# A change to a kernel

A Trainium2 kernel in raw Bass. Each change is traced through the code before it is run; then its result is given, and at the end why.

## The inputs

From the reference program:

~~~python
D_MODEL = 1024
BATCH = 1
SEQ = 512
DEPTH = 1
DEC_BATCH = 8
DEC_SEQ = 1
PAST_LEN = 2048
PAGE_SIZE = 128
HEAD_DIM = 64
N_HEADS = 8
N_KV_HEADS = 2
GROUP = N_HEADS // N_KV_HEADS
ATTN_WIDTH = N_HEADS * HEAD_DIM
KV_WIDTH = N_KV_HEADS * HEAD_DIM
POOL_WIDTH = D_MODEL - ATTN_WIDTH
POOL_WINDOWS = (2, 4, 8, 16)
POOL_GROUP = POOL_WIDTH // len(POOL_WINDOWS)
POOL_BUF = max(POOL_WINDOWS) - 1
IN_WIDTH = ATTN_WIDTH + 2 * KV_WIDTH + POOL_WIDTH
WINDOW = 128
ATTN_BLOCK = 128
N_BUCKETS = 32
MAX_EXACT = 16
REL_MAX_DIST = 128
N_EXPERTS = 32
TOP_K = 4
D_FF = D_MODEL
SWIGLU_LIMIT = 7.0
SWIGLU_ALPHA = 1.702
MOE_BLOCK = 128
EPS = 1e-6
NEG_INF = -1e30
kernel_name = "hybrid_swa_pool_moe_adaln_step"
_drawn_inputs = setup_inputs
def setup_inputs(seed: int = 0) -> dict:
    key = jax.random.key(seed)
    ks = jax.random.split(key, 26)
    def nrm(k, shape, scale):
        return jax.random.normal(k, shape, jnp.float32) * scale
    W_BUF = min(WINDOW, PAST_LEN)
    D = D_MODEL
    return {
        'x_prompt': nrm(ks[0], (BATCH, SEQ, D), 1.0),
        'x_sample': nrm(ks[1], (DEC_BATCH, DEC_SEQ, D), 1.0),
        'cache_k': nrm(ks[2], (DEPTH, DEC_BATCH, W_BUF, N_KV_HEADS, HEAD_DIM), 1.0),
        'cache_v': nrm(ks[3], (DEPTH, DEC_BATCH, W_BUF, N_KV_HEADS, HEAD_DIM), 1.0),
        'state_pool': nrm(ks[4], (DEPTH, DEC_BATCH, POOL_BUF, POOL_WIDTH), 1.0),
        'c_prompt': nrm(ks[5], (BATCH, D), 1.0),
        'c_sample': nrm(ks[6], (DEC_BATCH, D), 1.0),
        'rel_bias': nrm(ks[7], (N_BUCKETS, N_HEADS), 0.5),
        'norm_mix': 1.0 + nrm(ks[8], (DEPTH, D), 0.1),
        'w_ada': nrm(ks[9], (DEPTH, D, 6 * D), D ** -0.5),
        'b_ada': nrm(ks[10], (DEPTH, 6 * D), 0.02),
        'w_in': nrm(ks[11], (DEPTH, D, IN_WIDTH), D ** -0.5),
        'q_norm': 1.0 + nrm(ks[12], (DEPTH, HEAD_DIM), 0.1),
        'k_norm': 1.0 + nrm(ks[13], (DEPTH, HEAD_DIM), 0.1),
        'sinks': nrm(ks[14], (DEPTH, N_HEADS), 1.0),
        'w_pool': nrm(ks[15], (DEPTH, len(POOL_WINDOWS), POOL_GROUP, POOL_GROUP), POOL_GROUP ** -0.5),
        'pool_scale': 0.5 + nrm(ks[16], (DEPTH, POOL_WIDTH), 0.1),
        'w_out': nrm(ks[17], (DEPTH, D, D), D ** -0.5),
        'norm_ffn': 1.0 + nrm(ks[18], (DEPTH, D), 0.1),
        'w_router': nrm(ks[19], (DEPTH, D, N_EXPERTS), D ** -0.5),
        'b_router': nrm(ks[20], (DEPTH, N_EXPERTS), 0.01),
        'w1': nrm(ks[21], (DEPTH, N_EXPERTS, D, 2 * D_FF), D ** -0.5),
        'b1': nrm(ks[22], (DEPTH, N_EXPERTS, 2 * D_FF), 0.01),
        'w2': nrm(ks[23], (DEPTH, N_EXPERTS, D_FF, D), D_FF ** -0.5),
        'b2': nrm(ks[24], (DEPTH, N_EXPERTS, D), 0.01),
    }
def setup_inputs(seed=0):
    import zlib
    import numpy as np
    out = dict(_drawn_inputs(seed))
    spreads = {}
    factors = {'b1': 8.0, 'b2': 8.0}
    for name, (base, spread) in spreads.items():
        noise = np.random.default_rng([zlib.crc32(name.encode()), seed]).standard_normal(out[name].shape)
        drawn = base * np.exp(spread * noise) if base else spread * noise
        out[name] = __import__('jax').numpy.asarray(drawn.astype(out[name].dtype))
    for name, factor in factors.items():
        out[name] = (out[name] * factor).astype(out[name].dtype)
    return out
~~~

## The kernel

This version passes the check below. Parts that the changes do not touch are left out, as marked.

~~~python
from contextlib import ExitStack
import numpy as np
import concourse.bass as bass
from concourse import mybir
from concourse.alu_op_type import AluOpType as ALU
ACT = mybir.ActivationFunctionType
AX_X = mybir.AxisListType.X
F32, F32R, BF16, I32, U32 = (mybir.dt.float32, mybir.dt.float32r, mybir.dt.bfloat16, mybir.dt.int32,
                             mybir.dt.uint32)
P = 128
D = 1024
SEQ, NS = 512, 8
TOK = SEQ + NS
# ... lines 14 to 18 left out
NE, TOPK, DFF = 32, 4, 1024
LIMIT, ALPHA, EPS, NEG = 7.0, 1.702, 1e-6, -1e30
TP = SEQ // P
TT = TP + 1
ROWS = [P] * TP + [NS]
TURN = [0, 1, 2, TP, 3]
KC = D // P
LINE = 3 * P - 1
UNITS, W1_UNITS = 12, 8
BIAS_BUFS = 3
RING = 13
ADA_SLOTS, ADA_MORE = 3, 3
ORDER = "CCBBCBDDADDBBCCDADCBDDADCBCBCBDD"
PINNED = 2
SPLIT = "AB"
CAP = {"A": 256, "B": 128, "C": 64, "D": 32}
ROWS_PER = {"A": 1, "B": 1, "C": 2, "D": 4}
HALVES = {"A": 4, "B": 2, "C": 1, "D": 1}
RANKED = list(range(PINNED)) + sorted(range(PINNED, NE), key=lambda p: "ABCD".index(ORDER[p]))
RANK_CAP = [CAP[ORDER[p]] for p in RANKED]
EXTRAS = 24
FAR = 4096
C_KEY, C_RANK, C_NO, C_SLOT = 0, NE, 2 * NE, 3 * NE
N_ROWS = 3 * NE + 256
# ... lines 43 to 48 left out
HB = counted([HALVES[c] for c in ORDER])
SB = counted([HALVES[c] if c in SPLIT else 0 for c in ORDER])
BB = counted([2 if c == "A" else 1 for c in ORDER])
GATHERED = [16 * sum(2 if c == "A" else 1 for c in ORDER[p % 2:p + 1:2]) for p in range(NE)]
def pe_order():
    units = []
# ... lines 55 to 61 stand in the diff
EARLY = [(1, u) for u in range(1, 5)]
LOADS = [(0, u) for u in range(UNITS)] + [unit for unit in pe_order() if unit[0] and unit not in EARLY]
FREED = [unit for unit in pe_order() if unit not in EARLY]
SLOT = {unit: n for n, unit in enumerate(LOADS[:RING])}
for after, unit in zip(FREED, LOADS[RING:]):
    SLOT[unit] = SLOT[after]
ALL_USED = NE * UNITS
SPLIT_UNITS = [unit for unit in pe_order() if ORDER[unit[0]] in SPLIT]
NTH = {unit: n for n, unit in enumerate(SPLIT_UNITS)}
HI = 4
def unit_dmas(p, u):
    return 2 if u < W1_UNITS and ORDER[p] == "A" else 1
def arrivals():
    total, at = [0] * RING, {}
    for unit in LOADS:
        total[SLOT[unit]] += 16 * unit_dmas(*unit)
# ... lines 78 to 83 stand in the diff
    return o["y_prompt"][0, t * P:(t + 1) * P, :] if t < TP else o["y_sample"].rearrange("b t d -> (b t) d")
class Record:
    pass
def build(nc, i, o):
    m = Record()
    m.i, m.o = i, o
    with ExitStack() as ctx:
        def sem(name):
            return ctx.enter_context(nc.semaphore(name))
        m.sem = sem
        def dram(name, shape, dt):
            return nc.dram_tensor(name, shape, dt).ap()
        base = (nc.sbuf_base + 63) // 64 * 64
        size = {F32: 4, F32R: 4, BF16: 2, I32: 4, U32: 4}
        def at(name, shape, dt, offset):
            return nc.alloc_sbuf_tensor_at(name, shape, dt, offset=offset)
        kept = [base]
        def small(name, shape, dt=F32):
# ... lines 102 to 108 stand in the diff
        m.found = small("found", [P, NE, TT, 5], BF16)
        m.cnt = small("cnt", [P, NE])
# ... lines 111 to 138 left out
        def ot(name, shape, dt=F32):
            t = at(name, shape, dt, over[0])
            over[0] += (int(np.prod(shape[1:])) * size[dt] + 31) // 32 * 32
            assert over[0] <= kept_end
            return t
        raw0 = (kept_end + 63) // 64 * 64
        SLOT_B = 2048 * 4
# ... lines 146 to 155 left out
        m.sp = at("sp", [NS * BUF, PW], F32, s3 + 2048)
# ... lines 157 to 231 left out
        e_at = [raw0 + RING * SLOT_B]
        def et(name, shape, dt=F32):
            t = at(name, shape, dt, e_at[0])
            e_at[0] += (int(np.prod(shape[1:])) * size[dt] + 31) // 32 * 32
            return t
# ... lines 237 to 239 left out
        m.ost = et("ost", [P, D])
        m.bt = et("bt", [12, BIAS_BUFS, 512], F32R)
        e_at[0] = max(e_at[0], H0 + 45696)
        m.sel = et("sel_sb", [12, 9, P], F32R)
        m.sel_row = et("sel_row", [12, 6], F32R)
        m.rows = et("rows_sb", [P, N_ROWS])
        m.offs = et("offs_sb", [P, 3])
        assert e_at[0] <= r0
        x0 = e_at[0]
# ... lines 249 to 252 left out
        aT0 = e_at[0]
        hi0, xTl0, aTl0 = raw0 + RING * SLOT_B, x0 + 3 * KC * P * 4, aT0 + 2 * KC * P * 4
# ... lines 255 to 264 left out
        m.slot_raw = ot("slot_raw", [P, 2])
        m.slot_tok = ot("slot_tok", [P, 6, 2], I32)
        m.slot_gate = ot("slot_gate", [P, 6, 2])
# ... lines 268 to 270 left out
        m.part = ot("part", [P, NE])
# ... lines 272 to 274 left out
        m.zero_e = ot("zero_e", [P, NE])
        m.ex = ot("ex", [P, NE])
        m.base = ot("base", [P, EXTRAS])
        m.eid = ot("eid", [P, NE + EXTRAS + 1], I32)
        m.warm = ot("warm", [P, 1])
# ... lines 280 to 291 stand in the diff
        m.modd = dram("modd", [4, 9, D], F32)
        m.bd = dram("bd", [NE, 12, 512], F32R)
        m.raw_in = [sem(f"raw_in{u}") for u in range(RING)]
        m.early_in = sem("early_in")
        m.x1_out, m.x1_last = sem("x1_out"), sem("x1_last")
# ... lines 297 to 300 left out
def head(nc, m):
    i, o, bank, sem = m.i, m.o, m.bank, m.sem
# ... lines 303 to 449 left out
    def tok(t):
        return slice(t * P, t * P + ROWS[t])
# ... lines 452 to 471 left out
    with nc.Block() as block:
        @block.sync
        def _(sp):
# ... lines 475 to 479 left out
            def load_ada(n):
                c, half = n // 2, n % 2
# ... lines 482 to 559 left out
        def _(gp):
            gp.memset(m.ident[:], 0.0).then_inc(s.pad_ready, 1)
            gp.wait_ge(s.pad_ready, 1)
            gp.affine_select(out=m.ident[:], in_=m.ident[:], compare_op=ALU.not_equal, fill=1.0, base=0,
                             pattern=[[-1, P]], channel_multiplier=1).then_inc(s.ident_ready, 1)
# ... lines 565 to 610 left out
            rows = m.bd.rearrange("e (s l) c -> e s l c", l=2)
# ... lines 612 to 662 left out
            gp.affine_select(out=m.tri[:], in_=m.tri[:], compare_op=ALU.is_ge, fill=0.0, base=0,
                             pattern=[[1, P]], channel_multiplier=-1).then_inc(s.r_init, 1)
            gp.wait_ge(s.r_init, 3)
            gp.iota(m.iota_e[:], pattern=[[1, NE]], base=0, channel_multiplier=0,
                    allow_small_or_imprecise_dtypes=True).then_inc(s.r_init, 1)
            gp.wait_ge(s.r_init, 4)
            gp.iota(m.tok_no[:], pattern=[[0, TT]], base=0, channel_multiplier=1,
                    allow_small_or_imprecise_dtypes=True).then_inc(s.r_init, 1)
# ... lines 671 to 894 left out
        def _(v):
# ... lines 896 to 1113 left out
            def place():
# ... lines 1115 to 1122 left out
            def mixed(t):
# ... lines 1124 to 1132 left out
                for a in range(parts):
                    cs = slice(D // parts * a, D // parts * (a + 1))
                    out = bank[4 + 2 * (t % 2) + a][0:R, :] if t < TP else bank[3][32 * a:32 * a + R, 256:512]
                    done = v.tensor_tensor(m.h2[0:R, n % 2, cs], out, gm[0:R, cs], ALU.mult)
# ... lines 1137 to 1172 left out
        def _(pe):
# ... lines 1174 to 1182 left out
            def ada(n):
                c, half = n // 2, n % 2
# ... lines 1185 to 1296 left out
            def score(t, banks=range(4)):
# ... lines 1298 to 1300 left out
                for j in banks:
# ... lines 1302 to 1310 left out
                    half = slice(64 * odd, 64 * odd + 64)
# ... lines 1312 to 1499 left out
def experts(nc, m):
    bank, i, o = m.bank, m.i, m.o
    sem = m.sem
    unit_used, gu_free = sem("unit_used"), sem("gu_free")
    gmin_ready, silu_ready, act_ready = sem("gmin_ready"), sem("silu_ready"), sem("act_ready")
    ta_tr, a_ev, tx_tr, x_ev = sem("ta_tr"), sem("a_ev"), sem("tx_tr"), sem("x_ev")
    al_done, xl_done, mid_used, hi_done, lo_done = (sem(n) for n in ("al_done", "xl_done", "mid_used", "hi_done",
                                                                     "lo_done"))
    idx_step = sem("idx_step")
    xg_in = [sem("xg_in_even"), sem("xg_in_odd")]
    idx_ready, pc_ready = sem("idx_ready"), sem("pc_ready")
    oh_ready, i_done = sem("oh_ready"), sem("i_done")
    bias_in = [sem(f"b12_in{n}") for n in range(BIAS_BUFS)]
    bias_used, out_ev, scat_done = sem("b12_used"), sem("out_ev"), sem("scat_done")
# ... lines 1514 to 1528 stand in the diff
        extra = eng.value_load(m.eid[0:1, NE + EXTRAS:NE + EXTRAS + 1], min_val=0, max_val=EXTRAS)
        with eng.Fori(0, EXTRAS // 4) as four:
            with eng.If(four * 4 < extra):
                with eng.Fori(0, 4) as q:
                    with eng.If(four * 4 + q < extra):
# ... lines 1534 to 1550 left out
    def out_rows(p, b):
        c = ORDER[p]
        if p == NE - 1:
            return m.gu[:, 1, 0:D // ROWS_PER[c]]
        if b:
            return m.gu[:, 1:3, :].rearrange("p a n -> p (a n)")
        return m.ost[:, 0:D // ROWS_PER[c]]
# ... lines 1558 to 1564 left out
    with nc.Block() as block:
        @block.sync
        def _(sp):
            m.load_unit(sp, 1, *EARLY[1])
            sp.wait_ge(m.x1_last, 2 * 16)
# ... lines 1570 to 1572 left out
            for n in range(UNITS + 1, len(LOADS)):
# ... lines 1574 to 1576 left out
                if p >= PINNED and not u:
                    e[p] = sp.value_load(m.eid[0:1, p:p + 1], min_val=0, max_val=NE - 1)
# ... lines 1579 to 1614 stand in the diff
            def load_bias(e, buf):
                gp.dma_start(m.bt[:, buf, :], m.bd[ds(e), :, :].rearrange("e r c -> (e r) c")).then_inc(bias_in[buf], 16)
# ... lines 1617 to 1633 left out
            def gather(p):
# ... lines 1635 to 1638 left out
                if p >= 2:
                    gp.wait_ge(tx_tr, HB[p - 1])
                for b in range(blocks(ORDER[p])):
                    gp.indirect_dma_start(m.xg[p % 2][:, b, 0:D // n], None, h2d_of[n],
                                          bass.IndirectOffsetOnAxis(ap=m.slot_tok[:, p % 6, b:b + 1], axis=0),
                                          bounds_check=limit[n], oob_is_err=False).then_inc(xg_in[p % 2], 16)
            def scatter(p):
                n = ROWS_PER[ORDER[p]]
                for b in range(blocks(ORDER[p])):
                    k = BB[p] + b
                    gp.wait_ge(out_ev, k + 1)
                    if k:
                        gp.wait_ge(scat_done, 16 * k)
                    gp.indirect_dma_start(yd_of[n],
                                          bass.IndirectOffsetOnAxis(ap=m.slot_tok[:, p % 6, b:b + 1], axis=0),
                                          out_rows(p, b), None, bounds_check=limit[n], oob_is_err=False,
                                          compute_op=ALU.add).then_inc(scat_done, 16)
# ... lines 1656 to 1667 left out
                pick_static(p)
            gp.wait_ge(xg_init, 3)
# ... lines 1670 to 1679 stand in the diff
                gp.sem_inc(gathers, 1)
                load_bias(e, 0)
                gp.wait_ge(i_done, x + (NE + 1))
                gp.tensor_copy(m.bcol[:], m.base[:, ds(x)]).then_inc(pc_ready, 1)
                copy_columns(e, 0)
                gp.wait_ge(idx_ready, x + (NE + 1))
                gp.wait_ge(tx_tr, x * 2 + HB[NE])
                gp.sem_inc(gathers, 1)
# ... lines 1688 to 1705 stand in the diff
                k, n = x_place(c, g)
                to = (m.xTh if split else m.xT)[buf]
                act.wait_ge(tx_tr, before + g + 1)
                nc.scalar.copy(to[:, k:k + n, :].rearrange("p k n -> p (k n)"), bank[6][:, 0:n * P]).then_inc(x_ev, 1)
            def take_act(c, h, before, split):
                k, n = act_place(c, h)
                to = m.aTh if split else m.aT
                act.wait_ge(ta_tr, before + h + 1)
                nc.scalar.activation(to[:, k:k + n, :].rearrange("p k n -> p (k n)"), bank[7][:, 0:n * P],
                                     ACT.Copy, scale=1.0 / ALPHA).then_inc(a_ev, 1)
            def swish(c, h, before):
                gate = gate_up(c, h)[2]
                act.wait_ge(gmin_ready, before + h + 1)
                nc.scalar.activation(gate, gate, ACT.Silu, scale=ALPHA).then_inc(silu_ready, 1)
            def gated(p):
                if p < 0:
                    return
                c = ORDER[p]
                act.wait_ge(unit_used, USED[p, UNITS - 1])
                for b in range(blocks(c)):
                    k = BB[p] + b
                    if k and not b and p < NE - 1:
                        act.wait_ge(scat_done, 16 * k)
                    outs = out_banks(c, b)
                    for n, src in enumerate(outs):
                        w = src.shape[-1]
                        done = nc.scalar.activation(out_rows(p, b)[:, n * w:(n + 1) * w], src, ACT.Copy,
                                                    scale=m.slot_gate[:, p % 6, b:b + 1])
                    done.then_inc(out_ev, 1)
            high_count = [0]
            def high_to(place):
                while high_count[0] < len(SPLIT_UNITS) and USED[SPLIT_UNITS[high_count[0]]] <= place:
                    n = high_count[0]
                    slot = SLOT[SPLIT_UNITS[n]]
                    act.wait_ge(m.raw_in[slot], ARRIVED[SPLIT_UNITS[n]])
                    for h in range(2):
                        if not n + h:
                            act.wait_ge(unit_used, USED[EARLY[-1]])
                        if n >= 2:
                            act.wait_ge(*((unit_used, USED[SPLIT_UNITS[n - 2]]) if h else (mid_used, n - 1)))
# ... lines 1746 to 1751 left out
            def last_act(p, n):
                if p >= 0:
                    c = ORDER[p]
                    h = (2 if c == "A" else 0) + n
                    if h < HALVES[c]:
                        take_act(c, h, HB[p], c in SPLIT)
# ... lines 1758 to 1760 left out
            for p in range(NE):
                c = ORDER[p]
                if c == "A":
# ... lines 1764 to 1775 left out
                    take_act(c, 1, HB[p], True)
                    high_to(USED[p, 6] + 2)
                    static_x(p + 1, 0)
                    high_to(USED[p, 7] + 2)
# ... lines 1780 to 1785 stand in the diff
                last_act(p - 1, 1)
                for g in range(4):
                    high_to(USED[p, 4 + g] + 2)
                    static_x(p + 1, g)
                for h in range(HALVES[c]):
                    swish(c, h, HB[p])
                if p:
                    high_to(USED[p - 1, UNITS - 1] + 2)
                    gated(p - 1)
            last_act(NE - 1, 0)
            last_act(NE - 1, 1)
            gated(NE - 1)
            def one(x):
                for g in range(2):
                    take_x("B", g, 0, x * 2 + HB[NE], False)
                for h in range(2):
                    swish("B", h, x * 2 + HB[NE])
# ... lines 1803 to 1813 stand in the diff
        def _(v):
            steps = [0]
            def step(ins):
                ins.then_inc(rank_step, 1)
# ... lines 1818 to 1821 left out
            def one_hot(p):
# ... lines 1823 to 1831 left out
                if parts == 1:
                    v.tensor_tensor(m.oh[:, :, 0:n], at.unsqueeze(2).to_broadcast([P, TT, n]),
                                    slot.unsqueeze(1).to_broadcast([P, TT, n]), ALU.is_equal).then_inc(oh_ready, 1)
                else:
                    shape = [P, TT, parts, n]
                    v.tensor_tensor(m.oh[:, :, 0:P].rearrange("p t (q n) -> p t q n", q=parts),
                                    at.unsqueeze(2).unsqueeze(3).to_broadcast(shape),
                                    slot.unsqueeze(1).unsqueeze(2).to_broadcast(shape),
                                    ALU.is_equal).then_inc(oh_ready, 1)
            def indices(p):
# ... lines 1842 to 1845 left out
                v.wait_ge(i_done, p + 2 if p else 1)
# ... lines 1847 to 1852 stand in the diff
                if count > 1:
                    v.tensor_reduce(m.slot_gate[:, buf, 0:b], found[:, :, 2:5], AX_X, ALU.add)
# ... lines 1855 to 1860 stand in the diff
                v.tensor_scalar(gate, g, LIMIT, None, ALU.min).then_inc(gmin_ready, 1)
                v.wait_ge(ta_tr, before + first)
                v.tensor_scalar(up, u, LIMIT, -LIMIT, ALU.min, ALU.max).then_inc(gu_free, 1)
            def glu(c, h, before):
                _, _, gate, up = gate_up(c, h)
                v.wait_ge(gu_free, before + h + 1)
                v.wait_ge(silu_ready, before + h + 1)
                v.scalar_tensor_tensor(up, up, 1.0, gate, ALU.add, ALU.mult).then_inc(act_ready, 1)
            def swiglu(p, first, place):
                c = ORDER[p]
                v.wait_ge(unit_used, place)
                if p >= 2 and ORDER[p - 2] == "A" and c in "AB":
                    v.wait_ge(scat_done, 16 * BB[p - 1])
                if c in SPLIT:
                    limit(c, first, HB[p], first)
                    low_to(place + 2)
                    limit(c, first + 1, HB[p], first)
                    glu(c, first, HB[p])
                    glu(c, first + 1, HB[p])
                else:
                    limit(c, 0, HB[p], 0)
                    low_to(place + 2)
                    glu(c, 0, HB[p])
            low_count = [0]
            def low_to(place):
                while low_count[0] < len(SPLIT_UNITS) and USED[SPLIT_UNITS[low_count[0]]] <= place:
                    n = low_count[0]
                    slot = SLOT[SPLIT_UNITS[n]]
                    for h in range(2):
                        half = slice(h * D, (h + 1) * D)
                        v.wait_ge(hi_done, 2 * n + h + 1)
                        v.tensor_tensor(m.rawr[slot][:, half], m.raw[:, slot, half],
                                        m.hi[:, (2 * n + h) % HI, :].bitcast(F32), ALU.subtract).then_inc(lo_done, 1)
                    low_count[0] += 1
# ... lines 1895 to 1908 left out
            def last_act(p, n):
                low_act(p, (2 if ORDER[p] == "A" else 0) + n)
# ... lines 1911 to 1963 left out
            v.tensor_reduce(m.slot_gate[:, 0, 0:1], bank[6][:, 8:11].unsqueeze(1), AX_X, ALU.add).then_inc(gates_ready, 1)
# ... lines 1965 to 1971 left out
            for p in range(NE):
                c = ORDER[p]
                if c == "A":
# ... lines 1975 to 1984 left out
                    low_to(USED[p, 4] + 2)
                    low_act(p, 0)
                    low_to(USED[p, 5] + 2)
                    low_act(p, 1)
# ... lines 1989 to 1994 stand in the diff
                indices(p + 2)
                low_to(USED[p, 3] + 1)
                last_act(p - 1, 1)
                low_to(USED[p, 4] + 1)
                for g in range(4):
                    low_to(USED[p, 4 + g] + 1)
                    low_x(p + 1, g)
                    if not g:
                        one_hot(p + 3)
# ... lines 2004 to 2035 stand in the diff
            def mm(out, lhsT, rhs, start=False, stop=False):
                return nc.tensor.matmul(out, lhsT, rhs, start=start, stop=stop, skip_group_check=True)
# ... lines 2038 to 2043 left out
            def find_slots(p):
                if p < NE:
                    pe.wait_ge(oh_ready, p + 1)
                    if p > 1:
                        pe.wait_ge(x_ev, HB[p - 1])
                        pe.wait_ge(xl_done, SB[p - 1])
                    find(ORDER[p], m.pb[:, p % 4] if p else m.found[:, 0], 5 if p else 2)
            def turn_x(c, g, xg):
# ... lines 2052 to 2055 left out
                last.then_inc(tx_tr, 1)
            def turn_rows(p, g):
                if p < NE and g < HALVES[ORDER[p]]:
# ... lines 2059 to 2061 left out
                    else:
                        pe.wait_ge(x_ev, HB[p] + g)
# ... lines 2064 to 2167 left out
            def up_static(p, u):
                if ORDER[p] in SPLIT:
                    split_unit(p, u)
                elif (p, u) in EARLY:
                    pe.wait_ge(m.early_in, len(EARLY) * 16)
                    up_unit(ORDER[p], u, m.early[p, u][:], m.xT[p % 2])
                else:
                    slot = SLOT[p, u]
                    pe.wait_ge(m.raw_in[slot], ARRIVED[p, u])
                    up_unit(ORDER[p], u, m.raw[:, slot, :], m.xT[p % 2])
            def down(p):
                c = ORDER[p]
                pe.wait_ge(a_ev, HB[p + 1])
                pe.wait_ge(al_done, SB[p + 1])
                if p:
                    pe.wait_ge(out_ev, BB[p])
                down_bias(c, m.bt[:, p % BIAS_BUFS, :])
                for u in range(W1_UNITS, UNITS):
                    if c in SPLIT:
                        split_unit(p, u)
                    else:
                        slot = SLOT[p, u]
                        pe.wait_ge(m.raw_in[slot], ARRIVED[p, u])
                        down_unit(c, u, slot)
            def turn_last_act(p, n):
                if p >= 0:
                    c = ORDER[p]
                    h = (2 if c == "A" else 0) + n
                    if h < HALVES[c]:
                        turn_act(c, h, HB[p], SB[p] + (h if c in SPLIT else 0))
# ... lines 2198 to 2210 left out
            for p in range(NE):
                c = ORDER[p]
                pe.wait_ge(bias_in[p % BIAS_BUFS], 16 * (p // BIAS_BUFS + 1))
                if p:
                    pe.wait_ge(gu_free, HB[p])
                if p >= 2 and ORDER[p - 2] == "A" and c in "AB":
                    pe.wait_ge(out_ev, BB[p - 1])
                bias = m.bt[:, p % BIAS_BUFS, :]
                up_bias(c, 0, bias)
                pe.wait_ge(x_ev, HB[p + 1])
                pe.wait_ge(xl_done, SB[p + 1])
                if c == "A":
# ... lines 2223 to 2230 left out
                    pe.wait_ge(gu_free, HB[p] + 2)
                    up_bias(c, 1, bias)
                    up_static(p, 4)
                    turn_act(c, 0, HB[p], SB[p])
                    up_static(p, 5)
                    turn_act(c, 1, HB[p], SB[p] + 1)
                    up_static(p, 6)
# ... lines 2238 to 2243 stand in the diff
                        turn_last_act(p - 1, 0)
                    if u == 3:
                        turn_last_act(p - 1, 1)
                    if u == 2:
                        find_slots(p + 2)
                    if u >= 4:
                        turn_rows(p + 1, u - 4)
# ... lines 2251 to 2259 stand in the diff
                pe.wait_ge(idx_ready, x + (NE + 1))
                pe.wait_ge(xg_in[0], x * 16 + (GATHERED[NE - 2] + 16))
                turn_x("B", 0, m.xg[0])
                pe.wait_ge(x_ev, x * 2 + (HB[NE] + 1))
                turn_x("B", 1, m.xg[0])
                pe.wait_ge(x_ev, x * 2 + (HB[NE] + 2))
                pe.wait_ge(bias_in[0], x * 16 + 16 * (-(-NE // BIAS_BUFS) + 1))
                pe.wait_ge(gu_free, x * 2 + HB[NE])
                pe.wait_ge(out_ev, x + BB[NE])
# ... lines 2269 to 2272 left out
                for h in range(2):
                    turn_act("B", h, x * 2 + HB[NE], SB[NE])
                pe.wait_ge(a_ev, x * 2 + (HB[NE] + 2))
                down_bias("B", m.bt[:, 0, :])
# ... lines 2277 to 2282 stand in the diff
        ("new_v_prompt", (1, 1, P, NKV, HD)), ("new_pool_prompt", (1, 1, BUF, PW)),
        ("new_k_sample", (1, NS, P, NKV, HD)), ("new_v_sample", (1, NS, P, NKV, HD)),
# ... lines 2285 to 2289 left out
def constants():
# ... lines 2291 to 2301 left out
    rows = np.zeros((1, N_ROWS), np.float32)
# ... lines 2303 to 2315 left out
        for half in range(2):
# ... lines 2317 to 2324 left out
def kernel(**inputs):
# ... lines 2326 to 2328 left out
    arrays, ins, outs = {}, {}, {}
    for name, a in {**inputs, **constants()}.items():
        a = np.ascontiguousarray(a)
        arrays[f"in_{name}"] = a
        ins[name] = nc.dram_tensor(f"in_{name}", a.shape, mybir.dt.from_np(a.dtype), kind="ExternalInput").ap()
    for name, shape in OUTS:
        outs[name] = nc.dram_tensor(f"out_{name}", shape, F32, kind="ExternalOutput").ap()
# ... lines 2336 to 2338 left out
~~~

## The check

Each version is built for the chip and then run in the instruction-level simulator with its race detector on. The run must end, and the outputs must be finite and agree with the reference within bounds. A version can fail by a data race, a semaphore race, a deadlock, NaN or inf, wrong values, a read of memory that it has not written, or a refusal by the build. The simulator fills memory that was never written with NaN and refuses most reads of bytes that still belong to an earlier tile.

## Change 1, to the kernel above

~~~diff
--- before.py
+++ after.py
@@ -55,7 +55,7 @@
     for p in range(NE + 1):
         up = [(p, u) for u in range(W1_UNITS)] if p < NE else []
         down = [(p - 1, u) for u in range(W1_UNITS, UNITS)] if p else []
-        cut = 4 if p < NE and ORDER[p] == "A" else W1_UNITS
+        cut = 0 if p == NE - 1 else 4 if p < NE and ORDER[p] == "A" else W1_UNITS
         units += up[:cut] + down + up[cut:]
     return units
 USED = {unit: n + 1 for n, unit in enumerate(pe_order())}
@@ -78,6 +78,10 @@
         at[unit] = total[SLOT[unit]]
     return at, total
 ARRIVED, SLOT_TOTAL = arrivals()
+LAST_A = max(p for p in range(NE) if ORDER[p] == "A")
+LAST_SPLIT = max(p for p in range(NE) if ORDER[p] in SPLIT)
+assert all(ORDER[p] in "CD" for p in range(LAST_A + 2, NE, 2)) and ORDER[-2:] == "DD" and LAST_SPLIT < NE - 2
+X_PASS = 27
 def ds(i, n=1):
     return bass.ds(i, n)
 def y_rows(o, t):
@@ -102,7 +106,8 @@
             t = at(name, shape, dt, kept[0])
             kept[0] += (int(np.prod(shape[1:])) * size[dt] + 31) // 32 * 32
             return t
-        m.bank = [ctx.enter_context(nc.psum_tensor(f"bank{b}", [P, 512], F32)) for b in range(8)]
+        m.psum = ctx.enter_context(nc.psum_tensor("banks", [P, 8, 512], F32))
+        m.bank = [m.psum[:, b, :] for b in range(8)]
         m.ident = small("ident", [P, P])
         m.eps = small("eps", [P, 1])
         m.posm = small("posm", [P, NE, TT])
@@ -280,12 +285,19 @@
         m.cmp = at("cmp", [P, NE, NE], F32, aT0)
         m.behind = at("behind", [P, EXTRAS, NE], F32, x0 + KC * P * 4)
         m.begun = at("begun", [P, EXTRAS, NE], F32, aT0 + 4096)
-        m.yf = at("yf", [P, TP, D], F32, raw0)
-        m.yfs = at("yfs", [D // NS // 2, P], F32, raw0 + TP * 4096)
-        m.xf = at("xf", [P, TP, D], F32, raw0 + RING * SLOT_B)
-        m.gf = at("gf", [P, D], F32, x0 + 3 * KC * P * 4)
-        m.xfs = at("xfs", [D // NS // 2, P], F32, x0 + 5 * KC * P * 4)
-        m.gfs = at("gfs", [D // NS // 2, P], F32, x0 + 5 * KC * P * 4 + P * 4)
+        ROW_B = D * 4
+        xg0 = hi0 + HI * ROW_B
+        m.yf = at("yf", [P, TP, D], F32, hi0)
+        m.xf = [at(f"xf{n}", [P, D], F32, place)
+                for n, place in enumerate((xg0 + ROW_B, x0 + ROW_B, xTl0, xTl0 + ROW_B))]
+        m.gf = at("gf", [P, D], F32, aT0 + ROW_B)
+        m.sample_f = at("sample_f", [P, 3 * 256], F32, aTl0 + ROW_B)
+        m.xfs, m.gfs, m.yfs = (m.sample_f[:, 256 * n:256 * n + 256] for n in range(3))
+        m.ostg = at("ostg", [P, D], F32, xTl0 + 2 * ROW_B)
+        m.g_d = at("g_d", [P, 256], F32, aTl0 + ROW_B + 3072)
+        m.of_tok = ot("of_tok", [P, TOK])
+        m.tokens = et("tokens", [P, TOK])
+        assert e_at[0] <= nc.sbuf_usable_end
         m.h2d = dram("h2d", [TOK, D], F32)
         m.yd = dram("yd", [TOK, D], F32)
         m.skew = dram("skew", [NH, P * LINE], F32)
@@ -1514,15 +1526,21 @@
     xg_init, warmed = sem("xg_init"), sem("warmed")
     eid_ready, extra_ready, rank_step, gates_ready = (sem(n) for n in ("eid_ready", "extra_ready", "rank_step",
                                                                        "gates_ready"))
-    summed, gathers, stores = sem("summed"), sem("gathers"), sem("stores")
-    gf_in, f_scaled, f_added, f_ready, f_out = (sem(n) for n in ("gf_in", "f_scaled", "f_added", "f_ready", "f_out"))
+    gathers = sem("gathers")
+    gf_in, f_step, g_step, f_added, f_ready, f_out = (sem(n) for n in ("gf_in", "f_step", "g_step", "f_added", "f_ready",
+                                                                       "f_out"))
     y_in = [sem(f"y_in{t}") for t in range(TT)]
+    tokens_ready, tok_ready, scaled, combined = (sem(n) for n in ("tokens_ready", "tok_ready", "scaled", "combined"))
+    f_zero = sem("f_zero")
     yd_of = {n: m.yd.rearrange("t (h c) -> (t h) c", h=n) if n > 1 else m.yd for n in (1, 2, 4)}
     h2d_of = {n: m.h2d.rearrange("t (h c) -> (t h) c", h=n) if n > 1 else m.h2d for n in (1, 2, 4)}
+    GF_ALL = (TP + 1 + 8) * 16
     def tok(t):
         return slice(t * P, t * P + ROWS[t])
-    def by_64(rows):
-        return rows.rearrange("t (a c) -> (t a) c", c=P)
+    def quarter(rows, q):
+        return rows[:, 256 * q:256 * q + 256]
+    def in_quarter(tile, q):
+        return tile[32 * q:32 * q + NS, :]
     def blocks(c):
         return 2 if c == "A" else 1
     def extras(eng, body):
@@ -1579,36 +1597,32 @@
                 if n >= RING:
                     sp.wait_ge(unit_used, USED[FREED[n - RING]])
                 m.load_unit(sp, e[p], p, u)
+                if (p, u) == (X_PASS, 0):
+                    sp.wait_ge(unit_used, USED[LAST_A, UNITS - 1])
+                    sp.wait_ge(m.x1_out, 3 * 16)
+                    sp.wait_ge(m.x1_last, 2 * 16)
+                    for t in range(TP):
+                        sp.dma_start(m.xf[t][:], y_rows(o, t)).then_inc(gf_in, 16)
+                    sp.dma_start(m.gf[:], m.modd[3, NS:NS + 1, :].to_broadcast([P, D])).then_inc(gf_in, 16)
+                    sp.wait_ge(f_zero, 1)
+                    for q in range(4):
+                        sp.dma_start(in_quarter(m.xfs, q), quarter(y_rows(o, TP), q)).then_inc(gf_in, 16)
+                        sp.dma_start(in_quarter(m.gfs, q), quarter(m.modd[3, 0:NS, :], q)).then_inc(gf_in, 16)
             def load_extra(x):
                 ex = sp.value_load(m.eid[0:1, ds(x + NE)], min_val=0, max_val=NE - 1)
                 for u in range(UNITS):
                     sp.wait_ge(unit_used, x * UNITS + (ALL_USED + u + 1 - UNITS))
                     m.load_unit(sp, ex, 0, u)
-            sp.wait_ge(unit_used, USED[SPLIT_UNITS[-1]])
-            sp.dma_start(m.gf[:], m.modd[3, NS:NS + 1, :].to_broadcast([P, D])).then_inc(gf_in, 16)
-            sp.dma_start(m.gfs[:], by_64(m.modd[3, 0:NS, :])).then_inc(gf_in, 16)
-            sp.wait_ge(m.x1_out, 3 * 16)
-            sp.wait_ge(m.x1_last, 2 * 16)
-            for t in range(TP):
-                sp.dma_start(m.xf[:, t, :], y_rows(o, t)).then_inc(gf_in, 16)
-            sp.dma_start(m.xfs[:], by_64(y_rows(o, TP))).then_inc(gf_in, 16)
             sp.wait_ge(extra_ready, 1)
             sp.wait_ge(unit_used, ALL_USED)
             extra = extras(sp, load_extra)
-            sp.wait_ge(unit_used, extra * UNITS + ALL_USED)
-            sp.wait_ge(summed, 1)
             for t in range(TP):
-                sp.dma_start(m.yf[:, t, :], m.yd[tok(t), :]).then_inc(y_in[t], 16)
-            sp.dma_start(m.yfs[:], by_64(m.yd[tok(TP), :])).then_inc(y_in[TP], 16)
-            for t in range(TP):
-                if t == 1:
-                    sp.wait_ge(f_added, 1)
-                else:
-                    sp.wait_ge(f_ready, max(t, 1))
-                sp.dma_start(y_rows(o, t), m.yf[:, t, :]).then_inc(f_out, 16)
-            sp.wait_ge(f_ready, TP)
-            sp.dma_start(by_64(y_rows(o, TP)), m.yfs[:]).then_inc(f_out, 16)
-            sp.wait_ge(f_out, TT * 16)
+                sp.wait_ge(f_ready, extra * TT + (t + 1))
+                sp.dma_start(y_rows(o, t), m.xf[t][:]).then_inc(f_out, 16)
+            sp.wait_ge(f_ready, extra * TT + TT)
+            for q in range(4):
+                sp.dma_start(quarter(y_rows(o, TP), q), in_quarter(m.xfs, q)).then_inc(f_out, 16)
+            sp.wait_ge(f_out, (TP + 4) * 16)
         @block.gpsimd
         def _(gp):
             limit = {n: gp.to_reg(TOK * n - 1) for n in (1, 2, 4)}
@@ -1670,10 +1684,27 @@
             for p in range(NE + 2):
                 if p:
                     bias(p + 1)
-                if p >= 2:
+                if p >= 2 and p - 2 < NE - 1:
                     scatter(p - 2)
                 pick_static(p + 4)
                 gather(p + 2)
+                if p == LAST_A + 3:
+                    gp.wait_ge(unit_used, USED[LAST_A, UNITS - 1])
+                    gp.memset(m.sample_f[:], 0.0).then_inc(f_zero, 1)
+                if p == 3:
+                    gp.iota(m.tokens[:], pattern=[[1, TOK]], base=-FAR, channel_multiplier=0,
+                            allow_small_or_imprecise_dtypes=True).then_inc(tokens_ready, 1)
+            gp.wait_ge(scat_done, 16 * BB[NE - 1])
+            for t in (TP - 1, *range(TP - 1)):
+                gp.dma_start(m.yf[:, t, :], m.yd[tok(t), :]).then_inc(y_in[t], 16)
+            gp.wait_ge(f_zero, 1)
+            for q in range(4):
+                gp.dma_start(in_quarter(m.yfs, q), quarter(m.yd[tok(TP), :], q)).then_inc(y_in[TP], 16)
+            gp.wait_ge(gf_in, GF_ALL)
+            gp.wait_ge(y_in[TP - 1], 16)
+            gp.tensor_tensor(m.yf[:, TP - 1, :], m.yf[:, TP - 1, :], m.gf[:], ALU.mult).then_inc(g_step, 1)
+            gp.wait_ge(g_step, 1)
+            gp.tensor_tensor(m.xf[TP - 1][:], m.xf[TP - 1][:], m.yf[:, TP - 1, :], ALU.add).then_inc(g_step, 1)
             def one(x):
                 e = gp.value_load(m.eid[0:1, ds(x + NE)], min_val=0, max_val=NE - 1)
                 gp.wait_ge(bias_used, x + NE)
@@ -1688,18 +1719,8 @@
                 gp.indirect_dma_start(m.xg[0][:, 0, :], None, m.h2d,
                                       bass.IndirectOffsetOnAxis(ap=m.slot_tok[:, 0, 0:1], axis=0),
                                       bounds_check=limit[1], oob_is_err=False).then_inc(xg_in[0], 16)
-                gp.wait_ge(out_ev, x + (BB[NE] + 1))
-                gp.sem_inc(stores, 1)
-                gp.indirect_dma_start(m.yd, bass.IndirectOffsetOnAxis(ap=m.slot_tok[:, 0, 0:1], axis=0),
-                                      m.ost[:], None, bounds_check=limit[1], oob_is_err=False,
-                                      compute_op=ALU.add).then_inc(scat_done, 16)
-                gp.wait_ge(scat_done, x * 16 + 16 * (BB[NE] + 1))
-            gp.wait_ge(scat_done, 16 * BB[NE])
             gp.wait_ge(extra_ready, 1)
             extras(gp, one)
-            gp.sem_inc(summed, 1)
-            gp.wait_ge(f_scaled, 2)
-            gp.tensor_tensor(m.yf[:, 1, :], m.yf[:, 1, :], m.xf[:, 1, :], ALU.add).then_inc(f_added, 1)
         @block.scalar
         def _(act):
             def take_x(c, g, buf, before, split):
@@ -1780,6 +1801,11 @@
                     for h in range(2, 4):
                         swish(c, h, HB[p])
                     continue
+                if p == NE - 1:
+                    last_act(p - 1, 0)
+                    gated(p - 1)
+                    swish(c, 0, HB[p])
+                    continue
                 high_to(USED[p, 1] + 2)
                 last_act(p - 1, 0)
                 high_to(USED[p, 3] + 2)
@@ -1803,11 +1829,12 @@
                 for h in range(2):
                     take_act("B", h, x * 2 + HB[NE], False)
                 act.wait_ge(unit_used, x * UNITS + (ALL_USED + UNITS))
-                act.wait_ge(scat_done, x * 16 + 16 * BB[NE])
+                act.wait_ge(combined, x * TT + TT)
                 for n, src in enumerate(out_banks("B", 0)):
                     done = nc.scalar.activation(m.ost[:, n * 512:(n + 1) * 512], src, ACT.Copy,
                                                 scale=m.slot_gate[:, 0, 0:1])
                 done.then_inc(out_ev, 1)
+            act.wait_ge(scat_done, 16 * BB[NE - 1])
             act.wait_ge(extra_ready, 1)
             extras(act, one)
         @block.vector
@@ -1847,6 +1874,9 @@
                 if p >= 6:
                     v.wait_ge(scat_done, 16 * BB[p - 5])
                 slots(n, b, p % 6, p + 1)
+                if p == NE - 1:
+                    v.wait_ge(tokens_ready, 1)
+                    rows_of_tokens()
             def slots(n, b, buf, count):
                 found = bank[6][:, 0:5 * b].rearrange("p (b w) -> p b w", w=5)
                 v.tensor_reduce(m.slot_raw[:, 0:b], found[:, :, 0:2], AX_X, ALU.add).then_inc(idx_step, 1)
@@ -1855,6 +1885,24 @@
                 v.wait_ge(idx_step, count)
                 v.tensor_scalar(m.slot_tok[:, buf, 0:b], m.slot_raw[:, 0:b], float(n),
                                 m.offs[:, n // 2:n // 2 + 1], ALU.mult, ALU.add).then_inc(idx_ready, 1)
+            f_count = [0]
+            def f_next(ins):
+                ins.then_inc(f_step, 1)
+                f_count[0] += 1
+                v.wait_ge(f_step, f_count[0])
+            def rows_of_tokens():
+                v.tensor_scalar(m.of_tok[:], m.tokens[:], m.slot_raw[:, 0:1], None, ALU.is_equal).then_inc(tok_ready, 1)
+            def final_rows(n, t):
+                v.wait_ge(combined, n + 1)
+                if t == TP:
+                    v.tensor_tensor(m.yfs[0:96 + NS, :], m.bank[4 * (n % 2)][0:96 + NS, 0:256], m.gfs[0:96 + NS, :],
+                                    ALU.mult).then_inc(f_step, 1)
+                    v.wait_ge(f_step, f_count[0] + 1)
+                    v.tensor_tensor(m.xfs[0:96 + NS, :], m.xfs[0:96 + NS, :], m.yfs[0:96 + NS, :],
+                                    ALU.add).then_inc(f_ready, 1)
+                    return
+                rows = m.xf[t][:].rearrange("p (q c) -> p q c", c=256)
+                v.tensor_tensor(rows, rows, m.psum[:, 4 * (n % 2):4 * (n % 2) + 4, 0:256], ALU.add).then_inc(f_ready, 1)
             def limit(c, h, before, first):
                 g, u, gate, up = gate_up(c, h)
                 v.wait_ge(act_ready, before + first)
@@ -1989,6 +2037,15 @@
                     low_to(USED[p, 7] + 1)
                     swiglu(p, 2, USED[p, 7])
                     continue
+                if p == NE - 1:
+                    low_to(ALL_USED)
+                    v.wait_ge(gf_in, GF_ALL)
+                    for q in range(4):
+                        part = slice(32 * q, 32 * q + 32)
+                        copied = v.tensor_copy(m.g_d[part, :], m.gf[part, 256 * q:256 * q + 256])
+                    f_next(copied)
+                    swiglu(p, 0, USED[p, 7])
+                    continue
                 low_to(USED[p, 1] + 2)
                 last_act(p - 1, 0)
                 low_to(USED[p, 2] + 1)
@@ -2004,32 +2061,55 @@
                 swiglu(p, 0, USED[p, 7])
                 if p == ORDER.index("A") - 2:
                     extra_passes()
-            low_to(ALL_USED)
-            last_act(NE - 1, 0)
-            last_act(NE - 1, 1)
+            for t in range(TP - 1):
+                v.wait_ge(y_in[t], 16)
+                f_next(v.tensor_tensor(m.yf[:, t, :], m.yf[:, t, :], m.gf[:], ALU.mult))
+                f_next(v.tensor_tensor(m.xf[t][:], m.xf[t][:], m.yf[:, t, :], ALU.add))
+            v.wait_ge(y_in[TP], 4 * 16)
+            whole = slice(0, 96 + NS)
+            f_next(v.tensor_tensor(m.yfs[whole, :], m.yfs[whole, :], m.gfs[whole, :], ALU.mult))
+            f_next(v.tensor_tensor(m.xfs[whole, :], m.xfs[whole, :], m.yfs[whole, :], ALU.add))
+            v.wait_ge(unit_used, ALL_USED)
+            v.scalar_tensor_tensor(m.ostg[:, 0:256], bank[4][:, 0:256], m.slot_gate[:, (NE - 1) % 6, 0:1], m.g_d[:],
+                                   ALU.mult, ALU.mult).then_inc(scaled, 1)
+            v.wait_ge(g_step, 2)
+            for n, t in enumerate(range(TT)):
+                final_rows(n, t)
             def one(x):
                 v.wait_ge(pc_ready, x * 3 + (2 * NE + 1))
                 v.scalar_tensor_tensor(m.oh[:, :, 0:P], m.pcol[:, 0, :].unsqueeze(2).to_broadcast([P, TT, P]), m.bcol[:, 0:1],
                                        row(C_SLOT, P).unsqueeze(1).to_broadcast([P, TT, P]), ALU.subtract,
                                        ALU.is_equal).then_inc(oh_ready, 1)
                 v.wait_ge(i_done, x + (NE + 2))
-                v.wait_ge(scat_done, x * 16 + 16 * BB[NE])
+                v.wait_ge(tx_tr, x * 2 + HB[NE])
                 slots(1, 1, 0, x + (NE + 1))
+                v.wait_ge(combined, x * TT + TT)
+                rows_of_tokens()
                 v.wait_ge(unit_used, x * UNITS + (ALL_USED + W1_UNITS))
                 for h in range(2):
                     limit("B", h, x * 2 + HB[NE], 0)
                 for h in range(2):
                     glu("B", h, x * 2 + HB[NE])
+                v.wait_ge(unit_used, x * UNITS + (ALL_USED + UNITS))
+                for n in range(2):
+                    half = slice(512 * n, 512 * n + 512)
+                    done = v.scalar_tensor_tensor(m.ostg[:, half], bank[4 + n][:], m.slot_gate[:, 0, 0:1], m.gf[:, half],
+                                                  ALU.mult, ALU.mult)
+                done.then_inc(scaled, 1)
+                v.wait_ge(f_ready, x * TT + TT)
+                for n, t in enumerate(range(TT)):
+                    v.wait_ge(combined, x * TT + (TT + n + 1))
+                    if t == TP:
+                        v.tensor_tensor(m.yfs[whole, :], bank[4 * (n % 2)][whole, 0:256], m.gfs[whole, :],
+                                        ALU.mult).then_inc(f_step, 1)
+                        v.wait_ge(f_step, x + (f_count[0] + 2))
+                        v.tensor_tensor(m.xfs[whole, :], m.xfs[whole, :], m.yfs[whole, :], ALU.add).then_inc(f_ready, 1)
+                        continue
+                    rows = m.xf[t][:].rearrange("p (h c) -> p h c", c=512)
+                    v.tensor_tensor(rows, rows, m.psum[:, 4 * (n % 2):4 * (n % 2) + 2, :], ALU.add).then_inc(f_ready, 1)
+            v.wait_ge(scat_done, 16 * BB[NE - 1])
             v.wait_ge(extra_ready, 1)
             extras(v, one)
-            v.wait_ge(gf_in, 16 * (2 + TT))
-            for t in range(TT):
-                y, x, g = (m.yf[:, t, :], m.xf[:, t, :], m.gf[:]) if t < TP else (m.yfs[:], m.xfs[:], m.gfs[:])
-                v.wait_ge(y_in[t], 16)
-                v.tensor_tensor(y, y, g, ALU.mult).then_inc(f_scaled, 1)
-                if t != 1:
-                    v.wait_ge(f_scaled, t + 1)
-                    v.tensor_tensor(y, y, x, ALU.add).then_inc(f_ready, 1)
         @block.tensor
         def _(pe):
             tr = nc.tensor.transpose
@@ -2238,6 +2318,12 @@
                     turn_rows(p + 1, 0)
                     up_static(p, 7)
                     continue
+                if p == NE - 1:
+                    turn_last_act(p - 1, 0)
+                    down(p - 1)
+                    for u in range(W1_UNITS):
+                        up_static(p, u)
+                    continue
                 for u in range(W1_UNITS):
                     up_static(p, u)
                     if u == 1:
@@ -2251,9 +2337,33 @@
                 if p:
                     down(p - 1)
             turn_last_act(NE - 1, 0)
-            turn_last_act(NE - 1, 1)
             down(NE - 1)
+            def combine(before, quarters):
+                for n, t in enumerate(range(TT)):
+                    b = 4 * (n % 2)
+                    if n >= 2:
+                        pe.wait_ge(f_ready, before + (n - 1))
+                    for q in range(4):
+                        part, cols = (slice(32 * q, 32 * q + 32), slice(0, 256)) if quarters else (
+                            slice(0, P), slice(256 * q, 256 * q + 256))
+                        to = m.of_tok[part, tok(t)]
+                        if t == TP:
+                            rows = out_rows(NE - 1, 0) if quarters else m.ost[:]
+                            last = mm(bank[b][32 * q:32 * q + NS, 0:256], to, rows[part, cols], start=True, stop=True)
+                        elif quarters:
+                            last = mm(bank[b + q][:, 0:256], to, m.ostg[part, cols], start=True, stop=True)
+                        elif q < 2:
+                            last = mm(bank[b + q][:], to, m.ostg[:, 512 * q:512 * q + 512], start=True, stop=True)
+                    last.then_inc(combined, 1)
+            pe.wait_ge(tok_ready, 1)
+            pe.wait_ge(gu_free, HB[NE])
+            pe.wait_ge(x_ev, HB[NE])
+            pe.wait_ge(a_ev, HB[NE])
+            pe.wait_ge(scaled, 1)
+            pe.wait_ge(out_ev, BB[NE])
+            combine(0, True)
             def one(x):
+                pe.wait_ge(f_ready, x * TT + TT)
                 pe.wait_ge(oh_ready, x + (NE + 1))
                 pe.wait_ge(x_ev, x * 2 + HB[NE])
                 find("B", m.pb[:, 0])
@@ -2277,6 +2387,10 @@
                 for u in range(W1_UNITS, UNITS):
                     pe.wait_ge(m.raw_in[u], x * 16 + (SLOT_TOTAL[u] + 16))
                     down_unit("B", u, u)
+                pe.wait_ge(tok_ready, x + 2)
+                pe.wait_ge(scaled, x + 2)
+                pe.wait_ge(out_ev, x + (BB[NE] + 1))
+                combine(x * TT + TT, False)
             pe.wait_ge(extra_ready, 1)
             extras(pe, one)
 OUTS = [("y_prompt", (1, SEQ, D)), ("y_sample", (NS, 1, D)), ("new_k_prompt", (1, 1, P, NKV, HD)),
~~~

### Trace

1. The diff in order.
- `cut = 0` for `p == NE - 1` changes `pe_order`, and so USED, LOADS, FREED and SLOT.
- New asserts and `X_PASS = 27`.
- The eight banks become slices of one PSUM tensor, `m.psum`.
- yf, xf, gf, sample_f, ostg, g_d, of_tok and tokens get new places.
- New semaphores: f_step, g_step, tokens_ready, tok_ready, scaled, combined, f_zero.
- SP loads xf, gf, xfs and gfs at pass 27 and stores from xf.
- GpSimd drops scatter 31 and the extra scatters, loads yf and does the first multiply and add of tile 3.
- ACT, DVE and PE get a branch for p = 31.
- DVE adds `rows_of_tokens`, `final_rows` and ostg.
- PE adds `combine`.

2. Do the asserts hold? A stands at 8, 16 and 22, so LAST_A = 22. Positions 24, 26, 28, 30 are C, C, C, D. The last B is 29, so LAST_SPLIT = 29 < 30, and the string ends in DD. All hold.

3. Does PE issue follow the new USED? For p = 31 the list gives down(30), then up(31, 0..7); p = 32 gives down(31). The PE branch runs `turn_last_act(p - 1, 0)`, `down(p - 1)`, then eight `up_static`. They match. `e[31]` is still read at unit (31,0). D has one half, so the deleted `turn_last_act(NE - 1, 1)` did nothing.

4. Is there a cycle around pass 31? down(30) needs `a_ev` HB[31], which ACT gives in `last_act(p - 1, 0)`. `gated(30)` then gives out_ev and `scatter(30)` follows. DVE waits in `swiglu` for USED[31,7], which needs nothing from later DVE code. ACT's `swish` waits for gmin_ready, given by that `swiglu`. The later DVE wait on `y_in[t]` needs `scat_done` 16*BB[31], already in reach. No cycle.

5. Are the split units of pass 29 still prepared? Units (29,8..11) follow up(30). ACT at p = 30 runs `high_to(USED[29, 11] + 2)`, covering all four. DVE reaches `low_to(USED[30, 7] + 2)` and then, at p = 31, `low_to(ALL_USED)` before waiting for anything from pass 31. Closed.

6. Memory. ROW_B = 4096 = KC*P*4.
- xf0 is one row past xg0, the second block that only an A uses. xf1 is x0+4096. Even passes after 22 are C or D, at most 2048 bytes of x; an extra B needs exactly 4096, ending where xf1 begins.
- xf2 and xf3 lie in two rows of xTl0, gf in the second aT row, sample_f (3072) plus g_d (1024) in the second aTl row.
- ostg is the third xTl row, last needed at 29 and written after ALL_USED.
- yf covers the four `hi` rows and is loaded after `scat_done` 16*BB[31], hence after down(30) and all split units.

The xT, xg and aT declarations are left out; the offsets agree with the printed aliases. SP's `wait_ge(unit_used, USED[LAST_A, UNITS - 1])` closes the A readers.

7. Can SP hang on `f_zero`? GpSimd gives it at loop p = 25, after scatter(23) and gather(27). Scatter 23 needs down(23), which precedes up(25). Gather 27 needs tx_tr HB[26], the turn of pass 25, done during pass 24. Those weights were queued before (27,0). No hang.

8. Are the counts right? gf_in gets 4 + 1 + 8 = 13 DMAs; `GF_ALL` is 13*16. `y_in[TP]` gets four and DVE waits 4*16. f_step: g_d 1, three tiles 2 each gives 7, samples 2 gives 9, so f_count = 9. `final_rows` at TP takes it to 10 and waits 10. Extra x reaches 11+x and waits `x + (f_count[0] + 2)`, equal. f_ready gives 5 statically and 5 per extra; SP waits `extra * TT + (t + 1)`. scaled and tok_ready are 1, then x+2. out_ev is BB[32], then BB[32]+x+1.

9. Token selection. `tokens` holds t-4096. slot_raw holds the same shifted number, since `offs` restores FAR for the index. An empty slot is 0, outside -4096..-3577, so it selects nothing. `slots` waits idx_step before `rows_of_tokens` reads slot_raw. indices(31) runs in DVE iteration 29, tokens at GpSimd iteration 3.

10. `combine(0, True)`. Partitions 32q..32q+31 hold quarter q of 32 tokens. lhsT [32,128] times ostg [32,256] goes to bank b+q: four row tiles, four different banks. n=0 takes banks 0-3 (gu_free), n=1 banks 4-7 (scaled, out_ev, x_ev, a_ev), n=2 waits f_ready 1. `g_d` carries quarter q of gf on quadrant q, so the scale fits. Tile 3 gets GpSimd's sum before `v.wait_ge(g_step, 2)`.

11. Samples, n = 4: partitions 32q..32q+7 of bank 0 are written by four row tiles. The Trainium skill, on PSUM, warns about different row tiles in one bank, and measured the error in one bank × quadrant; here each tile has its own quadrant. DVE reads partitions 0..103, so the gaps hold n=2's finite values, multiplied by gfs zeros from the memset. No NaN.

12. Do two engines read bank 4 together? After ALL_USED, ACT's `gated(31)` reads the D output there, and DVE reads `bank[4][:, 0:256]` for ostg. Neither waits for the other. Extras repeat it on banks 4 and 5. The skill's PSUM page counts even a read against a read in one bank × quadrant as a collision on silicon. The bytes are not modified, so a detector of conflicting accesses need not object; whether this simulator counts two reads is not settled by the printed lines. This stays open as the main risk.

13. Extras. ACT rewrites ost after `combined` x*TT+TT. DVE rewrites of_tok after the same count. ostg follows it too. slot_tok buffer 0 waits tx_tr x*2+HB[NE], which proves the previous gather landed, and scatter(30) is closed by `scat_done` 16*BB[NE-1] before `extras`. PE's find into bank 6 waits f_ready x*TT+TT. SP's final stores wait for all additions. yd has no writer after scatter 30, and GpSimd reads it after that count.

14. Operands: each DVE instruction has at most one PSUM tensor input; GpSimd touches SBUF only; each matmul output is at most 512 fp32 in one bank. xf updates are separated by `f_next`, for tile 3 by `g_step`, and in the extras by `f_ready`. of_tok adds 2080 bytes and tokens 2080; the region totals are left out, with asserts at both.

15. Weighing: counts, order and aliases close. The riskiest new write is yf over `hi`, closed by `gp.wait_ge(scat_done, 16 * BB[NE - 1])`. The unordered pair of reads of bank 4 is the remaining doubt, possible rather than certain. The forecast is a pass, with a bank conflict as the alternative.

Verdict before the run: it passes the check (chance of passing: 66 in 100).

### Result

The version failed with a data race.

~~~text
PsumBankConflict: PSUM bank conflict (core 0): DVE READ(banks) and the earlier Activation READ(banks) both use PSUM bank 4, partitions 0-31, and nothing orders them: the earlier instruction is Activation instruction #652 and engine DVE is only synchronized with Activation instructions through #651.
Prior Instruction I-7639 : ACT Activation wait:S[unit_used]>=384 out=[dt.float32@gu_185_set+512:[[2048, 128], [1, 256]]] in=[dt.float32@banks_set+2048:[[4096, 128], [1, 256]], 0, dt.float32@slot_gate_199_set+2:[[12, 128], [1, 1]], 0] func=ActivationFunctionType.Copy  update:S[out_ev]++1
Current Instruction I-9184 : DVE TensorScalarPtr wait:S[unit_used]>=384 out=[dt.float32@ostg_222_set:[[1024, 128], [1, 256]]] in=[dt.float32@banks_set+2048:[[4096, 128], [1, 256]], dt.float32@slot_gate_199_set+2:[[12, 128], [1, 1]], dt.float32@g_d_223_set:[[256, 128], [1, 256]]] op0=AluOpType.mult reverse0=False op1=AluOpType.mult reverse1=False apply_transpose=False is_tensor_scalar_addr=False is_scalar_tensor_tensor=True is_tensor_tensor_scan=False negate_second_output=False  update:S[scaled]++1
~~~

## Trying a fix

Step 12 found this and left it open. Activation #652 is `gated(31)` reading bank 4, DVE's I-9184 the `m.ostg[:, 0:256]` product. Both wait only for `unit_used` 384; DVE has seen Activation through #651. The extras' reads of banks 4 and 5 share the slip.

~~~diff
--- before.py
+++ after.py
@@ -2071,4 +2071,5 @@
             f_next(v.tensor_tensor(m.xfs[whole, :], m.xfs[whole, :], m.yfs[whole, :], ALU.add))
             v.wait_ge(unit_used, ALL_USED)
+            v.wait_ge(out_ev, BB[NE])
             v.scalar_tensor_tensor(m.ostg[:, 0:256], bank[4][:, 0:256], m.slot_gate[:, (NE - 1) % 6, 0:1], m.g_d[:],
                                    ALU.mult, ALU.mult).then_inc(scaled, 1)
@@ -2092,4 +2093,5 @@
                     glu("B", h, x * 2 + HB[NE])
                 v.wait_ge(unit_used, x * UNITS + (ALL_USED + UNITS))
+                v.wait_ge(out_ev, x + (BB[NE] + 1))
                 for n in range(2):
                     half = slice(512 * n, 512 * n + 512)
~~~

`out_ev` reaches BB[NE] with the read in `gated(31)`, and BB[NE] + x + 1 with extra x's last read, so DVE's reads come after both. ACT then needs only `unit_used`, or a `combined` count that earlier DVE work already allows, so no cycle arises. PE still holds the banks through `scaled` and `out_ev`. The remaining risk is a race in the new combine or its aliases that the conflict hid; a pass is more likely. Chance of passing: 77 in 100.

The patched version passed the check.

The run confirms that the reported pair is now ordered and that no further fault shows; the patched version was not run on a chip. The patch cures the fault, giving up only the overlap of the ACT and DVE reads. The extras' wait was not tested alone, no printed line shows whether an extra runs on these inputs, and that ACT reads banks 4 and 5 there rests on the left-out `out_banks`, so it is likely.

## Why change 1 failed

The Trainium skill's PSUM page states the rule: two engines may not use one bank and quadrant at once, reads included. Before the change only ACT read the down result; DVE scaled `m.yf` from SBUF after the scatter, so no second reader existed. On a chip the page measured ScalarE read with VectorE read raising `PSUM_COLLISION`, mostly with wrong data; no run shows whether these two instructions would meet there.

The trace in hindsight. Step 12 named the exact pair and then left it open: "The bytes are not modified, so a detector of conflicting accesses need not object". That assumed a byte-based detector. The PSUM page, cited in the same step, includes reads against reads, and the absence of a DVE wait on `out_ev` was printed, so the missing order was certain. Step 15 called it "possible rather than certain" and forecast a pass; it should have ranked the fault first.

Step 10 holds: its `out_ev` and `scaled` are waits of PE, which order `combine` after both readers and do nothing between ACT and DVE. Step 14's check of one PSUM input per DVE instruction holds too, but it concerns legality and says nothing about two engines. The patched version puts a DVE wait on `out_ev` before the static read and before the extras' reads.

To carry over. When a change makes a second engine access a PSUM bank and quadrant that another engine also uses, look for waits that order the two accesses, directly or through a third engine. A shared wait on the PE semaphore does not order two readers, and reads of one bank and quadrant collide when they meet in time.
